# A change to a kernel

A Trainium2 kernel in Tile. Each change is traced through the code before it is run; then its result is given, and at the end why.

## The inputs

From the reference program:

~~~python
D_MODEL = 1024
BATCH = 1
SEQ = 256
DEPTH = 2
RMS_EPS = 1e-6
Q_BLOCK = 128
NEG_INF = -1e30
T5_BUCKETS = 32
T5_MAX_EXACT = T5_BUCKETS // 2
T5_MAX_DISTANCE = 1024
DIFF_HEADS = 4
DIFF_HEAD_DIM = 64
DIFF_QK_WIDTH = DIFF_HEADS * 2 * DIFF_HEAD_DIM
DIFF_V_WIDTH = DIFF_HEADS * 2 * DIFF_HEAD_DIM
MOBA_HEADS = 4
MOBA_HEAD_DIM = 128
MOBA_BLOCK = 256
MOBA_TOPK = 3
MOBA_Q_CHUNK = 32
MOBA_WIDTH = MOBA_HEADS * MOBA_HEAD_DIM
MLA_HEADS = 8
MLA_Q_RANK = 256
MLA_KV_RANK = 128
MLA_NOPE_DIM = 64
MLA_ROPE_DIM = 32
MLA_V_DIM = 64
MLA_WIDTH = MLA_HEADS * MLA_V_DIM
ROPE_THETA = 10000.0
N_BRANCH = 3
BRANCH_WIDTH = 512
N_BIAS_HEADS = DIFF_HEADS + MOBA_HEADS
D_FF = 4 * D_MODEL
IN_SPLITS = (DIFF_QK_WIDTH, DIFF_QK_WIDTH, DIFF_V_WIDTH,
             MOBA_WIDTH, MOBA_WIDTH, MOBA_WIDTH,
             MLA_Q_RANK, MLA_KV_RANK, MLA_ROPE_DIM,
             N_BRANCH * D_MODEL)
IN_OFFSETS = tuple(sum(IN_SPLITS[:i + 1]) for i in range(len(IN_SPLITS) - 1))
def setup_inputs(seed: int = 0) -> dict:
    key = jax.random.key(seed)
    ks = jax.random.split(key, 20)
    def nrm(k, shape, scale):
        return jax.random.normal(k, shape, jnp.float32) * scale
    x = nrm(ks[0], (BATCH, SEQ, D_MODEL), 1.0)
    offsets = jax.random.randint(ks[1], (BATCH, 1), 0, 4096, dtype=jnp.int32)
    positions = offsets + jnp.arange(SEQ, dtype=jnp.int32)[None, :]
    return {
        'x': x,
        'positions': positions,
        'rel_bias': nrm(ks[2], (T5_BUCKETS, N_BIAS_HEADS), 0.5),
        'norm_mix_pre': 1.0 + nrm(ks[3], (DEPTH, D_MODEL), 0.05),
        'norm_mix_post': 1.0 + nrm(ks[4], (DEPTH, D_MODEL), 0.05),
        'norm_mlp_pre': 1.0 + nrm(ks[5], (DEPTH, D_MODEL), 0.05),
        'norm_mlp_post': 1.0 + nrm(ks[6], (DEPTH, D_MODEL), 0.05),
        'w_in': nrm(ks[7], (DEPTH, D_MODEL, D_IN), D_MODEL ** -0.5),
        'diff_lambda': nrm(ks[8], (DEPTH, 4, DIFF_HEAD_DIM), 0.1),
        'diff_subln': 1.0 + nrm(ks[9], (DEPTH, 2 * DIFF_HEAD_DIM), 0.05),
        'mla_q_norm': 1.0 + nrm(ks[10], (DEPTH, MLA_Q_RANK), 0.05),
        'mla_w_uq': nrm(ks[11], (DEPTH, MLA_Q_RANK, MLA_HEADS * (MLA_NOPE_DIM + MLA_ROPE_DIM)), MLA_Q_RANK ** -0.5),
        'mla_kv_norm': 1.0 + nrm(ks[12], (DEPTH, MLA_KV_RANK), 0.05),
        'mla_w_ukv': nrm(ks[13], (DEPTH, MLA_KV_RANK, MLA_HEADS * (MLA_NOPE_DIM + MLA_V_DIM)), MLA_KV_RANK ** -0.5),
        'w_branch': nrm(ks[14], (DEPTH, N_BRANCH, BRANCH_WIDTH, D_MODEL), BRANCH_WIDTH ** -0.5),
        'w_out': nrm(ks[15], (DEPTH, D_MODEL, D_MODEL), D_MODEL ** -0.5),
        'w_up': nrm(ks[16], (DEPTH, D_MODEL, D_FF), D_MODEL ** -0.5),
        'w_down': nrm(ks[17], (DEPTH, D_FF, D_MODEL), D_FF ** -0.5),
    }
def setup_inputs(seed=0):
    import zlib
    import numpy as np
    out = dict(_drawn_inputs(seed))
    spreads = {}
    factors = {'mla_q_norm': 5.9, 'mla_kv_norm': 3.0}
    for name, (base, spread) in spreads.items():
        noise = np.random.default_rng([zlib.crc32(name.encode()), seed]).standard_normal(out[name].shape)
        drawn = base * np.exp(spread * noise) if base else spread * noise
        out[name] = __import__('jax').numpy.asarray(drawn.astype(out[name].dtype))
    for name, factor in factors.items():
        out[name] = (out[name] * factor).astype(out[name].dtype)
    return out
~~~

## The kernel

This version passes the check below. Parts that the changes do not touch are left out, as marked.

~~~python
import math
from contextlib import ExitStack
import concourse.bass as bass
import concourse.tile as tile
from concourse import mybir
from concourse.masks import make_identity
from concourse._compat import with_exitstack
F32 = mybir.dt.float32
BF16 = mybir.dt.bfloat16
F32R = mybir.dt.float32r
I32 = mybir.dt.int32
AF = mybir.ActivationFunctionType
OP = mybir.AluOpType
D = 1024
S = 256
DEPTH = 2
KT = D // 128
# ... lines 18 to 20 left out
OFF = dict(dq=0, dk=512, dv=1024, mq=1536, mk=2048, mv=2560, c=3072, g=3488)
# ... lines 22 to 25 left out
SIN_COEF = (1.0, -0.1666666716337204, 0.008333330973982811, -0.00019840845197904855,
            2.7524476990947733e-06, -2.3874981991411914e-08)
BUCKET_START = tuple(range(17)) + (21, 27, 35, 46, 59, 77, 99, 128, 166, 216)
@with_exitstack
def trunk(ctx: ExitStack, tc: tile.TileContext, x, positions, rel_bias, norm_mix_pre, norm_mix_post,
          norm_mlp_pre, norm_mlp_post, w_in, diff_lambda, diff_subln, mla_q_norm, mla_w_uq,
          mla_kv_norm, mla_w_ukv, w_branch, w_out, w_up, w_down, onehot, inv_freq, out):
    nc = tc.nc
    PSUM = bass.MemoryType.PSUM
    consts = ctx.enter_context(tc.tile_pool(name="consts", bufs=1))
    raws = ctx.enter_context(tc.tile_pool(name="raws", bufs=4))
    whi = ctx.enter_context(tc.tile_pool(name="whi", bufs=6))
# ... lines 38 to 45 stand in the diff
    p_acc = ctx.enter_context(tc.tile_pool(name="pacc", bufs=4, space=PSUM))
    p_mm = ctx.enter_context(tc.tile_pool(name="pmm", bufs=2, space=PSUM))
    p_tr = ctx.enter_context(tc.tile_pool(name="ptr", bufs=2, space=PSUM))
    def slab_tile(shape, name):
        return slab.tile(shape, F32, tag="slab", name=name)
    def slab_r(name):
# ... lines 52 to 59 stand in the diff
        return p_acc.tile([128, 512], F32, tag="acc", name=name)
    def mm_tile(name):
        return p_mm.tile([128, 512], F32, tag="mm", name=name)
    def tr_tile(name):
# ... lines 64 to 89 stand in the diff
        nc.scalar.activation(dst_hi, src, AF.Copy)
        nc.vector.tensor_tensor(dst_lo, src, dst_hi.bitcast(F32), op=OP.subtract)
    def chunk(src, nk, c, name, parts=None):
        n = nk * c
        raw = raws.tile([128, 1024], F32, tag="raw", name=f"raw_{name}")
        rv = raw[:, :n].rearrange("p (k c) -> p k c", k=nk)
        nc.sync.dma_start(rv, src)
        hi = whi.tile([128, 1024], F32R, tag="hi", name=f"hi_{name}")
        lo = wlo.tile([128, 1024], F32R, tag="lo", name=f"lo_{name}")
        if parts is None:
            split(hi[:, :n], lo[:, :n], raw[:, :n])
        else:
            at = 0
            for v in parts(raw):
                m = v.shape[1] * v.shape[2]
                o = [t[:, at:at + m].rearrange("p (a b) -> p a b", a=v.shape[1]) for t in (hi, lo)]
                split(o[0], o[1], v)
                at += m
        return [(hi[:, k * c:(k + 1) * c], lo[:, k * c:(k + 1) * c]) for k in range(nk)]
    def wslice(w2d, k0, nk, c0, c):
        return w2d[k0 * 128:(k0 + nk) * 128, c0:c0 + c].rearrange("(k p) c -> p k c", p=128)
    def load_t(w2d, c0, c, name, kts=KT):
        nk = 1024 // c
        r = []
        for k0 in range(0, kts, nk):
            r += chunk(wslice(w2d, k0, nk, c0, c), nk, c, f"{name}_{k0}")
        return r
    def load_f(w2d, c0, name, kts=KT):
        r = []
        for k0 in range(0, kts, 4):
            r += chunk(wslice(w2d, k0, 4, c0, 256), 4, 256, f"{name}_{k0}")
        return [[(h[:, b * 128:(b + 1) * 128], l[:, b * 128:(b + 1) * 128]) for h, l in r] for b in range(2)]
    def mm3(ps, stat, mov, first, last):
        (sh, sl), (mh, ml) = stat, mov
        nc.tensor.matmul(ps, sh, mh, start=first, stop=False)
        nc.tensor.matmul(ps, sh, ml, start=False, stop=False)
        nc.tensor.matmul(ps, sl, mh, start=False, stop=last)
    def mm_group(ps, stats, movs):
        n = len(stats)
        for i in range(n):
            mm3(ps, stats[i], movs[i], i == 0, i == n - 1)
    def toks(act, t):
        return [(h[:, t * 128:(t + 1) * 128], l[:, t * 128:(t + 1) * 128]) for h, l in act]
    def new_act(name):
# ... lines 134 to 157 stand in the diff
        tc.add_manual_dep(i.ins, before.ins.name,
                          mybir.DependencyInfo(mybir.DependencyClass.NoSync, mybir.DependencyReason.DATA),
                          reason="issue order of one engine")
    def load_post(w, l, before):
        t = slab_tile([128, D], "wpost")
        row = w[l]
# ... lines 164 to 170 stand in the diff
            nc.scalar.activation(junk, ps2[h][:], AF.Square, scale=1.0 / 32.0, accum_out=parts[:, h:h + 1])
            nc.vector.tensor_tensor(yw[:, h * 512:(h + 1) * 512], ps2[h][:],
                                    wpost[:, h * 512:(h + 1) * 512], op=OP.mult)
        v = small_tile("pnv", 1)
        nc.vector.tensor_scalar(v, parts[:, 0:1], parts[:, 1:2], EPS if eps_col is None else eps_col,
                                op0=OP.add, op1=OP.add)
        q = small_tile("pnq", 1)
# ... lines 178 to 184 stand in the diff
    rope_s = consts.tile([128, 2, 32], F32, name="rope_s")
# ... lines 186 to 198 stand in the diff
        scr = dram.tile([9, 384], F32, name="scr")
        nc.gpsimd.dma_start(scr, cb)
        a = scr[:]
        nc.gpsimd.dma_start(bias, bass.AP(tensor=a.tensor, offset=a.offset,
                                          ap=[[1, 128], [384, 9], [1, 256]]))
    def setup_rope():
        pi = consts.tile([128, 2], I32, name="posi")
        nc.gpsimd.dma_start(pi, positions.rearrange("o (t p) -> p (o t)", p=128))
        fr = consts.tile([128, 16], F32, name="freq")
        nc.gpsimd.dma_start(fr, bass.AP(tensor=inv_freq.tensor, offset=inv_freq.offset, ap=[[0, 128], [1, 16]]))
# ... lines 209 to 215 stand in the diff
            for j in range(2):
                V.tensor_scalar(ang[:, t, j, :], fr, pf[:, t:t + 1], None, op0=OP.mult)
        V.tensor_scalar(k[:, :, 0, :], ang[:, :, 0, :], 1.0 / math.pi, MAGIC, op0=OP.mult, op1=OP.add)
        V.tensor_scalar(k[:, :, 1, :], ang[:, :, 1, :], 1.0 / math.pi, 0.5, op0=OP.mult, op1=OP.add)
        V.tensor_scalar(k[:, :, 1, :], k[:, :, 1, :], MAGIC, None, op0=OP.add)
        V.tensor_scalar(k, k, MAGIC, None, op0=OP.subtract)
        V.tensor_scalar(d, k, 0.5, MAGIC, op0=OP.mult, op1=OP.add)
        V.tensor_scalar(d, d, MAGIC, 2.0, op0=OP.subtract, op1=OP.mult)
        V.tensor_tensor(d, k, d, op=OP.subtract)
        V.tensor_tensor(d, d, d, op=OP.mult)
        V.tensor_scalar(d, d, -2.0, 1.0, op0=OP.mult, op1=OP.add)
        V.tensor_scalar(k[:, :, 1, :], k[:, :, 1, :], 0.5, None, op0=OP.subtract)
        for c in PI_PARTS:
            V.scalar_tensor_tensor(ang, k, -c, ang, op0=OP.mult, op1=OP.add)
        V.tensor_tensor(z, ang, ang, op=OP.mult)
        V.tensor_scalar(y, z, SIN_COEF[5], SIN_COEF[4], op0=OP.mult, op1=OP.add)
        for c in SIN_COEF[3::-1]:
            V.tensor_tensor(y, y, z, op=OP.mult)
            V.tensor_scalar(y, y, c, None, op0=OP.add)
        V.tensor_tensor(y, y, ang, op=OP.mult)
        V.tensor_tensor(y, y, d, op=OP.mult)
        V.tensor_copy(rope_c[:, :, 0:16], y[:, :, 1, :])
        V.tensor_copy(rope_c[:, :, 16:32], y[:, :, 1, :])
# ... lines 239 to 249 stand in the diff
        nc.vector.tensor_reduce(dots, pv, axis=mybir.AxisListType.X, op=OP.add)
        nc.scalar.activation(dots, dots, AF.Exp)
        for l in range(DEPTH):
            li = 0.8 - 0.6 * math.exp(-0.3 * l)
            nc.vector.tensor_scalar(lam[:, l:l + 1], dots[:, 2 * l:2 * l + 1], dots[:, 2 * l + 1:2 * l + 2], li,
# ... lines 255 to 262 stand in the diff
            row = bias[:, brow, 0:c1 - c0]
            back = bass.AP(tensor=row.tensor, offset=row.offset + c1 - c0 - 1, ap=[row.ap[0], [-1, c1 - c0]])
            nc.vector.tensor_tensor_reduce(out=e[:, c0:c1], in0=ps[:, c0:c1], in1=back,
                                           scale=-1.0, scalar=3e38, op0=OP.add, op1=OP.min,
                                           accum_out=nm[:, qt:qt + 1])
            last_exp[0] = nc.scalar.activation(e[:, c0:c1], e[:, c0:c1], AF.Exp, bias=nm[:, qt:qt + 1],
                                               scale=-1.0, accum_out=sm[:, qt:qt + 1])
        return e, sm
    def scores(q, k):
        ps = acc_tile("sc")
        nc.tensor.matmul(ps[:, 0:128], q[:, 0:128], k[:, 0:128], start=True, stop=True)
        nc.tensor.matmul(ps[:, 128:384], q[:, 128:256], k, start=True, stop=True)
        return ps
    def transpose_p(p):
# ... lines 277 to 283 stand in the diff
        rs = small_tile("rs", 2, 6)
        nc.vector.reciprocal(rs, sm)
        nc.vector.tensor_scalar(e[:, 0:128], e[:, 0:128], rs[:, 0:1], None, op0=OP.mult)
        nc.vector.tensor_scalar(e[:, 128:384], e[:, 128:384], rs[:, 1:2], None, op0=OP.mult)
# ... lines 288 to 296 stand in the diff
        rr = small_tile("rr", 2, 2)
        epst = small_tile("epst", 2, 2)
        rb = consts.tile([128, 256], F32, tag="rb", name="rb", bufs=1)
        wc = []
        for k0 in range(0, KT, 2):
# ... lines 302 to 314 stand in the diff
        ckv = slab_r("ckv")
        rope = work.tile([128, 2, 9, 32], F32, tag="rope", name="rope", bufs=1)
        cns = []
        for t in range(2):
            pc = pcs[t]
            cs = small_tile("cs", 2)
            nc.scalar.activation(junk[:, 0:256], pc[:, 0:256], AF.Square, scale=1.0 / 16.0, accum_out=cs[:, 0:1])
            nc.scalar.activation(junk[:, 256:384], pc[:, 256:384], AF.Square, scale=128.0 ** -0.5,
                                 accum_out=cs[:, 1:2])
            cv = small_tile("cv", 2)
            nc.vector.tensor_scalar(cv, cs, epst[:, t:t + 1], None, op0=OP.add)
            cr = small_tile("cr", 2)
            rpow(cr, cv, 2)
            cn = prep_tile("cn", 384)
            nc.scalar.activation(cn[:, 0:256], pc[:, 0:256], AF.Copy, scale=cr[:, 0:1])
            nc.vector.tensor_scalar(cn[:, 256:384], pc[:, 256:384], cr[:, 1:2], None, op0=OP.mult)
            nc.vector.tensor_scalar(rope[:, t, 8, :], pc[:, 384:416], rr[:, t:t + 1], None, op0=OP.mult)
            cns.append(cn)
        prb = tr_tile("prb")
        for t in range(2):
            nc.tensor.transpose(prb[:, t * 128:(t + 1) * 128], rr[:, t:t + 1].to_broadcast([128, 128]), ident[:])
        nc.vector.tensor_copy(rb, prb[:, :256])
        rb2 = rb[:, None, :].to_broadcast([128, 2, 256])
        def v_proj(off, name):
            w = load_t(win, off, 512, f"{name}{l}")
            v = slab_tile([128, 2, 512], name)
            for t in range(2):
                ps = mm_tile(f"p{name}")
                mm_group(ps[:], toks(act, t), w)
                nc.scalar.activation(v[:, t, :], ps[:], AF.Copy, scale=rr[:, t:t + 1])
            return v
        def qk_proj(off_q, off_k, p, scale, name):
            r = slab_tile([128, 2, 2, 256], f"{name}{p}")
            for j, off in ((0, off_q), (1, off_k)):
                w = load_f(win, off + p * 256, f"{name}{l}{p}{j}")
                ps = mm_tile(f"p{name}")
                for b in range(2):
                    mm_group(ps[:, b * 256:(b + 1) * 256], w[b], act)
                nc.vector.scalar_tensor_tensor(r[:, j], ps.rearrange("p (b s) -> p b s", b=2),
                                               scale if j == 0 else 1.0, rb2, op0=OP.mult, op1=OP.mult)
            return r
        def latents():
            for t in range(2):
                cn = cns[t]
                p = tr_tile("pcn")
                for j in range(3):
                    nc.tensor.transpose(p[:, j * 128:(j + 1) * 128], cn[:, j * 128:(j + 1) * 128], ident[:])
                for j, (dst, b, col) in enumerate(((cq, 0, 32 + 2 * l), (cq, 1, 33 + 2 * l), (ckv, 0, 36 + l))):
                    hi = dst[:, 0, b, t * 128:(t + 1) * 128]
                    lo = dst[:, 1, b, t * 128:(t + 1) * 128]
                    src = p[:, j * 128:(j + 1) * 128]
                    nc.scalar.activation(hi, src, AF.Copy, scale=cols[:, col:col + 1])
                    nc.vector.scalar_tensor_tensor(lo, src, cols[:, col:col + 1], hi.bitcast(F32),
                                                   op0=OP.mult, op1=OP.subtract)
        dv = v_proj(OFF['dv'], "dv")
        dqk = [qk_proj(OFF['dq'], OFF['dk'], p, 0.125, "dqk") for p in range(2)]
        if l == 0:
            setup_bias()
            setup_lam()
            setup_rope()
        latents()
        o_a = []
        for p in range(2):
            ot = out_r(f"oa{p}")
# ... lines 379 to 388 stand in the diff
                nc.vector.scalar_tensor_tensor(ratio, ratio, lam[:, l:l + 1], s1, op0=OP.mult, op1=OP.mult)
                se = small_tile("se", 2)
                nc.gpsimd.tensor_tensor(se, s1, s1, op=OP.mult)
                nc.gpsimd.tensor_scalar(se, se, EPS, None, op0=OP.mult)
                for qt, sl in ((0, slice(0, 128)), (1, slice(128, 384))):
# ... lines 394 to 405 stand in the diff
                                         scale=128.0 ** -0.5, accum_out=ss[:, qt:qt + 1])
                nc.gpsimd.tensor_tensor(ss, ss, se, op=OP.add)
                sr = small_tile("sr", 2)
                rpow(sr, ss, 2)
# ... lines 410 to 416 stand in the diff
                nc.scalar.activation(hi, pt2[:, :256], AF.Copy, scale=subc[:, l:l + 1])
                nc.vector.scalar_tensor_tensor(lo, pt2[:, :256], subc[:, l:l + 1], hi.bitcast(F32),
                                               op0=OP.mult, op1=OP.subtract)
        mv = v_proj(OFF['mv'], "mv")
        mqk = [qk_proj(OFF['mq'], OFF['mk'], p, 128.0 ** -0.5, "mqk") for p in range(2)]
        o_b = []
# ... lines 423 to 437 stand in the diff
                        lambda raw: [raw[:, :768].rearrange("p (h c) -> p h c", c=96)[:, :, 0:64],
                                     raw[:, :768].rearrange("p (h c) -> p h c", c=96)[:, :, 64:96]])
        (ukv,) = chunk(mla_w_ukv[l].rearrange("p (o c) -> p o c", o=1), 1, 1024, f"ukv{l}",
                       lambda raw: [raw.rearrange("p (h c) -> p h c", c=128)[:, :, 0:64],
                                    raw.rearrange("p (h c) -> p h c", c=128)[:, :, 64:128]])
        acq = [(cq[:, 0, j, :], cq[:, 1, j, :]) for j in range(2)]
        akv = [(ckv[:, 0, 0, :], ckv[:, 1, 0, :])]
        sc = 96.0 ** -0.5
        lqk = {}
        def sub(pairs, c0, c):
            return [(h[:, c0:c0 + c], lo[:, c0:c0 + c]) for h, lo in pairs]
        prq = mm_tile("prq")
# ... lines 450 to 464 stand in the diff
            mm_group(pv[:], toks(akv, t), sub([ukv], 512, 512))
            nc.scalar.activation(vl[:, t, :], pv[:], AF.Copy)
        prt = tr_tile("prt")
# ... lines 468 to 477 stand in the diff
        nc.vector.tensor_copy(kr[:32], prk[:32, 0:256])
        o_c = []
        for p in range(2):
            g = p
            for par in range(2):
                lqk[g, par] = slab_tile([128, 2, 2, 256], f"lqk{g}{par}")
            pq = mm_tile("pqn")
            for j in range(2):
                mm_group(pq[:, j * 256:(j + 1) * 256], sub(uq, (2 * g + j) * 128, 128), acq)
            pk = mm_tile("pkn")
            for j in range(2):
                mm_group(pk[:, j * 256:(j + 1) * 256], sub([ukv], (2 * g + j) * 128, 128), akv)
            for par in range(2):
                qv = pq[par * 64:(par + 1) * 64].rearrange("p (j s) -> p j s", j=2)
                kv = pk[par * 64:(par + 1) * 64].rearrange("p (j s) -> p j s", j=2)
                nc.scalar.activation(lqk[g, par][0:64, 0], qv, AF.Copy, scale=sc)
                nc.vector.tensor_copy(lqk[g, par][0:64, 1], kv)
            for i in range(4):
                nc.vector.tensor_copy(lqk[g, i % 2][64:96, 0, i // 2, :],
                                      qr[32 * i:32 * i + 32, g * 256:(g + 1) * 256])
            for par in range(2):
# ... lines 499 to 523 stand in the diff
                for j in range(2):
# ... lines 525 to 541 stand in the diff
                    nc.gpsimd.tensor_tensor(m, m, r, op=OP.add)
            mv_ = m.rearrange("p (b s) -> p b s", b=2)
            nc.scalar.activation(mixed[d][:, 0], mv_, AF.Copy)
# ... lines 545 to 574 stand in the diff
        GN = D_FF // 512
        wu = w_up[l]
        us = {}
        relus = []
        def up(g):
            us[g] = [out_r(f"u{p}") for p in range(2)]
# ... lines 581 to 590 stand in the diff
                    for j in range(4):
                        nc.tensor.transpose(pt[:, j * 128:(j + 1) * 128], r[:, j * 128:(j + 1) * 128], ident[:])
                    for p in range(2):
                        hi = us[g][p][:, 0, :, t * 128:(t + 1) * 128]
                        lo = us[g][p][:, 1, :, t * 128:(t + 1) * 128]
# ... lines 596 to 609 stand in the diff
                nc.scalar.activation(hi, rv, AF.Square)
                nc.gpsimd.tensor_tensor(r, r, r, op=OP.mult)
                nc.vector.tensor_tensor(lo, rv, hi.bitcast(F32), op=OP.subtract)
        accs = []
        held = []
        wd = w_down[l]
        def down(g):
            if not accs:
                accs.extend([acc_tile(f"pd{t}{h}") for h in range(2)] for t in range(2))
            for j in range(4):
                k = g * 4 + j
                (w,) = chunk(wslice(wd, k, 1, 0, D), 1, D, f"wd{l}_{k}")
                a = (us[g][j // 2][:, 0, j % 2, :], us[g][j // 2][:, 1, j % 2, :])
                if g < GN - 1:
                    for t in range(2):
                        acc_rows(accs, a, w, k, t, k == 0, False)
                else:
                    held.append((k, w, a))
        up(0)
        nc.vector.tensor_tensor(ep, ms, ms, op=OP.mult)
        nc.vector.tensor_scalar(ep, ep, EPS, None, op0=OP.mult)
        wpost = load_post(norm_mlp_post, l, relus[0])
        for g in range(1, GN):
# ... lines 633 to 653 stand in the diff
def kernel(**inputs):
    import numpy as _np
    import concourse.bacc as _bacc
    import concourse.tile as _tile
    from concourse import mybir as _mybir
    from concourse.bass_utils import run_bass_kernel_spmd as _run
    onehot = _np.zeros((32, 256), _np.float32)
    for i in range(256):
        onehot[max(b for b, s in enumerate(BUCKET_START) if s <= i), i] = 1.0
    inv_freq = _np.float32(10000.0) ** (-_np.arange(16, dtype=_np.float32) * _np.float32(2.0) / _np.float32(32.0))
    nc = _bacc.Bacc("TRN2", target_bir_lowering=False, num_devices=1)
    arrays, args = {}, []
    for name in _INS + ['onehot', 'inv_freq']:
# ... lines 667 to 670 left out
        args.append(nc.dram_tensor(f"in_{name}_dram", a.shape, _mybir.dt.from_np(a.dtype), kind="ExternalInput").ap())
    args.append(nc.dram_tensor("out_0_dram", (1, S, D), F32, kind="ExternalOutput").ap())
# ... lines 673 to 676 left out
~~~

## The check

Each version is built for the chip and then run in the instruction-level simulator with its race detector on. The run must end, and the outputs must be finite and agree with the reference within bounds. A version can fail by a data race, a semaphore race, a deadlock, NaN or inf, wrong values, a read of memory that it has not written, or a refusal by the build. The simulator fills memory that was never written with NaN and refuses most reads of bytes that still belong to an earlier tile. Tile gives a tile its slot at its first write; tiles of one tag take their slots in the order in which the code first writes them, while other ready work may be reordered; a deadlock over slots is found when the kernel is built.

## Change 1, to the kernel above

~~~diff
--- before.py
+++ after.py
@@ -38,8 +38,8 @@
     wlo = ctx.enter_context(tc.tile_pool(name="wlo", bufs=6))
     slab = ctx.enter_context(tc.tile_pool(name="slab", bufs=14))
     souts = ctx.enter_context(tc.tile_pool(name="souts", bufs=6))
-    gpool = ctx.enter_context(tc.tile_pool(name="gates", bufs=8))
-    work = ctx.enter_context(tc.tile_pool(name="work", bufs=7))
+    gpool = ctx.enter_context(tc.tile_pool(name="gates", bufs=12))
+    work = ctx.enter_context(tc.tile_pool(name="work", bufs=1))
     prep = ctx.enter_context(tc.tile_pool(name="prep", bufs=3))
     small = ctx.enter_context(tc.tile_pool(name="small", bufs=4))
     dram = ctx.enter_context(tc.tile_pool(name="dram", bufs=1, space=bass.MemoryType.DRAM))
@@ -52,8 +52,8 @@
         return slab.tile([128, 2, 2, 256], F32R, tag="slab", name=name)
     def out_r(name):
         return souts.tile([128, 2, 2, 256], F32R, tag="souts", name=name)
-    def work_tile(name, n=512):
-        return work.tile([128, n], F32, tag="work", name=name)
+    def work_tile(name, tag, n, bufs):
+        return work.tile([128, n], F32, tag=tag, name=name, bufs=bufs)
     def prep_tile(name, n=512):
         return prep.tile([128, n], F32, tag="prep", name=name)
     def acc_tile(name):
@@ -64,26 +64,30 @@
         return p_tr.tile([128, 512], F32, tag="tr", name=name)
     def small_tile(name, n=2, bufs=4):
         return small.tile([128, n], F32, tag=name, name=name, bufs=bufs)
-    xs = [consts.tile([128, D], F32, name=f"x{t}") for t in range(2)]
-    for t in range(2):
-        nc.sync.dma_start(xs[t], x[0, t * 128:(t + 1) * 128, :])
+    n_rows = 16 + 16 + 4 + 2 + 2
+    rows0 = consts.tile([16, 128], F32, name="rows0")
+    rows1 = consts.tile([n_rows - 16, 128], F32, name="rows1")
+    nc.scalar.dma_start(rows0, norm_mix_pre.rearrange("l (k p) -> (l k) p", p=128))
     ident = consts.tile([128, 128], F32, name="ident")
     make_identity(nc, ident[:])
     halves = consts.tile([128, 8], F32, name="halves")
     nc.gpsimd.memset(halves, -0.5)
-    n_rows = 16 + 16 + 4 + 2 + 2
-    rows = consts.tile([n_rows, 128], F32, name="rows")
-    nc.scalar.dma_start(rows[0:16], norm_mix_pre.rearrange("l (k p) -> (l k) p", p=128))
-    nc.scalar.dma_start(rows[16:32], norm_mlp_pre.rearrange("l (k p) -> (l k) p", p=128))
-    nc.scalar.dma_start(rows[32:36], mla_q_norm.rearrange("l (k p) -> (l k) p", p=128))
-    nc.scalar.dma_start(rows[36:38], mla_kv_norm)
-    nc.scalar.dma_start(rows[38:40], diff_subln)
     junk = consts.tile([128, 512], BF16, name="junk")
+    x_keep = dram.tile([2, 128, D], F32, name="x_keep")
+    def load_x(t, src):
+        r = slab_tile([128, D], "x")
+        nc.sync.dma_start(r, src)
+        return r
+    def more_rows():
+        nc.scalar.dma_start(rows1[0:16], norm_mlp_pre.rearrange("l (k p) -> (l k) p", p=128))
+        nc.scalar.dma_start(rows1[16:20], mla_q_norm.rearrange("l (k p) -> (l k) p", p=128))
+        nc.scalar.dma_start(rows1[20:22], mla_kv_norm)
+        nc.scalar.dma_start(rows1[22:24], diff_subln)
     cols = consts.tile([128, n_rows], F32, name="cols")
-    def setup_cols():
-        p = tr_tile("pcols")
-        nc.tensor.transpose(p[:, :n_rows], rows[:], ident[:n_rows, :n_rows])
-        nc.vector.tensor_copy(cols, p[:, :n_rows])
+    def setup_cols(rows, at, n):
+        p = acc_tile("pcols")
+        nc.tensor.transpose(p[:, :n], rows[:], ident[:n, :n])
+        nc.vector.tensor_copy(cols[:, at:at + n], p[:, :n])
     def rpow(o, v, n):
         nc.gpsimd.tensor_tensor(o, v, halves[:, :n], op=OP.pow)
     def split(dst_hi, dst_lo, src):
@@ -134,24 +138,27 @@
         return [slab_r(f"{name}{p}") for p in range(4)]
     def act_views(tiles):
         return [(tiles[k // 2][:, 0, k % 2, :], tiles[k // 2][:, 1, k % 2, :]) for k in range(KT)]
-    def transpose_in(tiles, t, wcol):
+    def transpose_in(tiles, xt, t, wcol):
         for half in range(2):
             p = tr_tile("pin")
             for j in range(4):
                 k = half * 4 + j
-                nc.tensor.transpose(p[:, j * 128:(j + 1) * 128], xs[t][:, k * 128:(k + 1) * 128], ident[:])
+                nc.tensor.transpose(p[:, j * 128:(j + 1) * 128], xt[:, k * 128:(k + 1) * 128], ident[:])
+            f = prep_tile("xt")
             for j in range(4):
                 k = half * 4 + j
-                hi = tiles[k // 2][:, 0, k % 2, t * 128:(t + 1) * 128]
-                lo = tiles[k // 2][:, 1, k % 2, t * 128:(t + 1) * 128]
-                src = p[:, j * 128:(j + 1) * 128]
-                nc.scalar.activation(hi, src, AF.Copy, scale=cols[:, wcol + k:wcol + k + 1])
-                nc.vector.scalar_tensor_tensor(lo, src, cols[:, wcol + k:wcol + k + 1], hi.bitcast(F32),
-                                               op0=OP.mult, op1=OP.subtract)
-    def mean_square(t, ms):
+                nc.scalar.activation(f[:, j * 128:(j + 1) * 128], p[:, j * 128:(j + 1) * 128], AF.Copy,
+                                     scale=cols[:, wcol + k:wcol + k + 1])
+            for j in range(2):
+                h = tiles[half * 2 + j]
+                src = f[:, j * 256:(j + 1) * 256].rearrange("p (b s) -> p b s", b=2)
+                hi, lo = h[:, 0, :, t * 128:(t + 1) * 128], h[:, 1, :, t * 128:(t + 1) * 128]
+                nc.vector.tensor_copy(hi, src)
+                nc.vector.tensor_tensor(lo, src, hi.bitcast(F32), op=OP.subtract)
+    def mean_square(xt, ms):
         parts = small_tile("msp", 2)
         for h in range(2):
-            nc.scalar.activation(junk, xs[t][:, h * 512:(h + 1) * 512], AF.Square, scale=1.0 / 32.0,
+            nc.scalar.activation(junk, xt[:, h * 512:(h + 1) * 512], AF.Square, scale=1.0 / 32.0,
                                  accum_out=parts[:, h:h + 1])
         nc.vector.tensor_scalar(ms, parts[:, 0:1], parts[:, 1:2], EPS, op0=OP.add, op1=OP.add)
     def order_after(i, before):
@@ -164,7 +171,7 @@
         i = nc.scalar.dma_start(t, bass.AP(tensor=row.tensor, offset=row.offset, ap=[[0, 128], [1, D]]))
         order_after(i, before)
         return t
-    def post_norm(t, ps2, wpost, eps_col):
+    def post_norm(xt, ps2, wpost, eps_col):
         parts = small_tile("pnp", 2)
         yw = slab_tile([128, D], "yw")
         for h in range(2):
@@ -178,7 +185,7 @@
         rpow(q, v, 1)
         for h in range(2):
             s = slice(h * 512, (h + 1) * 512)
-            nc.vector.scalar_tensor_tensor(xs[t][:, s], yw[:, s], q[:, 0:1], xs[t][:, s],
+            nc.vector.scalar_tensor_tensor(xt[:, s], yw[:, s], q[:, 0:1], xt[:, s],
                                            op0=OP.mult, op1=OP.add)
     bias = consts.tile([128, 9, 256], F32, name="bias")
     rope_c = consts.tile([128, 2, 32], F32, name="rope_c")
@@ -186,13 +193,13 @@
     lam = consts.tile([128, DEPTH], F32, name="lam")
     subc = consts.tile([128, DEPTH], F32, name="subc")
     def setup_bias():
-        oh = work_tile("oh", 256)[:32]
+        oh = prep_tile("oh", 256)[:32]
         nc.gpsimd.dma_start(oh, onehot)
         tab = consts.tile([32, 8], F32, name="tab")
         nc.gpsimd.dma_start(tab, rel_bias)
         p = tr_tile("pbias")
         nc.tensor.matmul(p[:8, :256], tab[:], oh[:], start=True, stop=True)
-        cb = work_tile("cb", 384)[:9]
+        cb = prep_tile("cb", 384)[:9]
         nc.gpsimd.memset(cb[:, 0:127], NEG)
         nc.gpsimd.memset(cb[:, 127:384], 0.0)
         nc.vector.tensor_copy(cb[:8, 127:383], p[:8, :256])
@@ -209,7 +216,7 @@
         pf = consts.tile([128, 2], F32, name="posf")
         nc.vector.tensor_copy(pf, pi)
         def rt(name):
-            return work_tile(name, 64).rearrange("p (t j f) -> p t j f", t=2, j=2)
+            return consts.tile([128, 64], F32, name=name).rearrange("p (t j f) -> p t j f", t=2, j=2)
         ang, k, z, y, d = rt("ang"), rt("rk"), rt("rz"), rt("ry"), rt("rd")
         V = nc.vector
         for t in range(2):
@@ -239,11 +246,11 @@
         V.tensor_scalar(rope_s[:, :, 0:16], y[:, :, 0, :], -1.0, None, op0=OP.mult)
         V.tensor_copy(rope_s[:, :, 16:32], y[:, :, 0, :])
     def setup_lam():
-        lv = work_tile("lamv")
+        lv = prep_tile("lamv")
         nc.gpsimd.dma_start(lv, bass.AP(tensor=diff_lambda.tensor, offset=diff_lambda.offset,
                                         ap=[[0, 128], [1, DEPTH * 256]]))
         v4 = lv.rearrange("p (g two d) -> p g two d", two=2, d=64)
-        pr = work_tile("lamp", 256)
+        pr = prep_tile("lamp", 256)
         pv = pr.rearrange("p (g d) -> p g d", d=64)
         nc.vector.tensor_tensor(pv, v4[:, :, 0, :], v4[:, :, 1, :], op=OP.mult)
         dots = consts.tile([128, 2 * DEPTH], F32, name="dots")
@@ -255,8 +262,8 @@
                                     op0=OP.subtract, op1=OP.add)
             nc.vector.tensor_scalar(subc[:, l:l + 1], cols[:, 38 + l:39 + l], -(1.0 - li), None, op0=OP.mult)
     last_exp = [None]
-    def softmax(ps, brow, tag):
-        e = work_tile(f"e{tag}", 384)
+    def softmax(ps, brow):
+        e = work_tile("e", "e", 384, 6)
         nm = small_tile("nm", 2, 6)
         sm = small_tile("sm", 2, 6)
         for qt, (c0, c1) in enumerate(((0, 128), (128, 384))):
@@ -277,7 +284,7 @@
         ps = tr_tile("ppt")
         for j in range(3):
             nc.tensor.transpose(ps[:, j * 128:(j + 1) * 128], p[:, j * 128:(j + 1) * 128], ident[:])
-        pt = work_tile("pt", 384)
+        pt = work_tile("pt", "pt", 384, 2)
         nc.scalar.activation(pt, ps[:, :384], AF.Copy)
         return pt
     def normalize_p(e, sm):
@@ -288,9 +295,7 @@
     def av_f(ps, pt, v0, v1):
         nc.tensor.matmul(ps, v0, pt[:, 0:256], start=True, stop=False)
         nc.tensor.matmul(ps[:, 128:256], v1, pt[:, 256:384], start=False, stop=True)
-    tiles = new_act("h")
-    w_next = None
-    def mixer(l, tiles):
+    def mixer(l, xs, tiles):
         act = act_views(tiles)
         win = w_in[l]
         ms = small_tile("ms", 2, 2)
@@ -302,13 +307,13 @@
             wc += chunk(wslice(win, k0, 2, OFF['c'], CW), 2, CW, f"c{l}_{k0}")
         pcs = []
         for t in range(2):
-            transpose_in(tiles, t, l * KT)
             pc = mm_tile("pc")
             mm_group(pc[:, :CW], toks(act, t), wc)
             pcs.append(pc)
-            mean_square(t, ms[:, t:t + 1])
-            if l == 0 and t == 0:
-                pass
+            mean_square(xs[t], ms[:, t:t + 1])
+        if l == 0:
+            more_rows()
+            setup_cols(rows1, 16, n_rows - 16)
         rpow(rr, ms, 2)
         nc.vector.tensor_scalar(epst, ms, EPS, None, op0=OP.mult)
         cq = slab_r("cq")
@@ -379,10 +384,11 @@
             o_a.append(ot)
             for hh in range(2):
                 h = 2 * p + hh
-                es = []
+                es, pss = [], []
                 for c in range(2):
                     ps = scores(dqk[p][c * 64:(c + 1) * 64, 0, hh, :], dqk[p][c * 64:(c + 1) * 64, 1, hh, :])
-                    es.append(softmax(ps, h, c))
+                    pss.append(ps)
+                    es.append(softmax(ps, h))
                 (e1, s1), (e2, s2) = es
                 ratio = small_tile("ratio", 2)
                 nc.vector.reciprocal(ratio, s2)
@@ -394,12 +400,12 @@
                     nc.vector.scalar_tensor_tensor(e1[:, sl], e2[:, sl], ratio[:, qt:qt + 1], e1[:, sl],
                                                    op0=OP.mult, op1=OP.subtract)
                 pt = transpose_p(e1)
-                po = tr_tile("pod")
+                po = pss[0]
                 vs = slice(h * 128, (h + 1) * 128)
                 nc.tensor.matmul(po[:, 0:128], pt[:, 0:128], dv[:, 0, vs], start=True, stop=True)
                 nc.tensor.matmul(po[:, 128:256], pt[:, 128:256], dv[:, 0, vs], start=True, stop=False)
                 nc.tensor.matmul(po[:, 128:256], pt[:, 256:384], dv[:, 1, vs], start=False, stop=True)
-                os_ = work_tile("os", 256)
+                os_ = work_tile("os", "os", 256, 2)
                 ss = small_tile("ss", 2)
                 for qt in range(2):
                     nc.scalar.activation(os_[:, qt * 128:(qt + 1) * 128], po[:, qt * 128:(qt + 1) * 128], AF.Square,
@@ -410,7 +416,7 @@
                 for qt in range(2):
                     nc.vector.tensor_scalar(os_[:, qt * 128:(qt + 1) * 128], po[:, qt * 128:(qt + 1) * 128],
                                             sr[:, qt:qt + 1], None, op0=OP.mult)
-                pt2 = tr_tile("pot")
+                pt2 = pss[1]
                 for qt in range(2):
                     nc.tensor.transpose(pt2[:, qt * 128:(qt + 1) * 128], os_[:, qt * 128:(qt + 1) * 128], ident[:])
                 hi, lo = ot[:, 0, hh, :], ot[:, 1, hh, :]
@@ -423,15 +429,15 @@
         for p in range(2):
             ot = out_r(f"ob{p}")
             o_b.append(ot)
-            po = acc_tile("pob")
             for hh in range(2):
                 h = 2 * p + hh
-                e, sm = softmax(scores(mqk[p][:, 0, hh, :], mqk[p][:, 1, hh, :]), 4 + h, 0)
+                ps = scores(mqk[p][:, 0, hh, :], mqk[p][:, 1, hh, :])
+                e, sm = softmax(ps, 4 + h)
                 normalize_p(e, sm)
                 pt = transpose_p(e)
                 vs = slice(h * 128, (h + 1) * 128)
-                av_f(po[:, hh * 256:(hh + 1) * 256], pt, mv[:, 0, vs], mv[:, 1, vs])
-            split_out(ot, po)
+                av_f(ps[:, :256], pt, mv[:, 0, vs], mv[:, 1, vs])
+                split_out(ot, hh, ps)
         uq = []
         for k in range(2):
             uq += chunk(mla_w_uq[l][k * 128:(k + 1) * 128, :].rearrange("p (o c) -> p o c", o=1), 1, 768, f"uq{l}{k}",
@@ -450,15 +456,17 @@
         for t in range(2):
             mm_group(prq[:, t * 256:(t + 1) * 256], toks(acq, t), sub(uq, 512, 256))
         nc.scalar.activation(rope[:, :, 0:8, :], prq.rearrange("p (t h c) -> p t h c", t=2, c=32), AF.Copy)
-        rot = work.tile([128, 2, 9, 32], F32, tag="rot", name="rot", bufs=1)
+        rots = []
         for t in range(2):
             ca = rope_c[:, t, None, :].to_broadcast([128, 9, 32])
             s0 = rope_s[:, t, None, 0:16].to_broadcast([128, 9, 16])
             s1 = rope_s[:, t, None, 16:32].to_broadcast([128, 9, 16])
-            nc.gpsimd.tensor_tensor(rot[:, t, :, 0:16], rope[:, t, :, 16:32], s0, op=OP.mult)
-            nc.gpsimd.tensor_tensor(rot[:, t, :, 16:32], rope[:, t, :, 0:16], s1, op=OP.mult)
+            rot = prep_tile("rot", 288).rearrange("p (h c) -> p h c", c=32)
+            rots.append(rot)
+            nc.gpsimd.tensor_tensor(rot[:, :, 0:16], rope[:, t, :, 16:32], s0, op=OP.mult)
+            nc.gpsimd.tensor_tensor(rot[:, :, 16:32], rope[:, t, :, 0:16], s1, op=OP.mult)
             nc.gpsimd.tensor_tensor(rope[:, t], rope[:, t], ca, op=OP.mult)
-            nc.gpsimd.tensor_tensor(rot[:, t], rot[:, t], rope[:, t], op=OP.add)
+            nc.gpsimd.tensor_tensor(rot, rot, rope[:, t], op=OP.add)
         vl = slab_tile([128, 2, 512], "vl")
         for t in range(2):
             pv = mm_tile("pvl")
@@ -468,10 +476,10 @@
         for t in range(2):
             for g in range(2):
                 nc.tensor.transpose(prt[:, g * 256 + t * 128:g * 256 + (t + 1) * 128],
-                                    rot[:, t, 4 * g:4 * g + 4, :].rearrange("p h c -> p (h c)"), ident[:])
+                                    rots[t][:, 4 * g:4 * g + 4, :].rearrange("p h c -> p (h c)"), ident[:])
         prk = tr_tile("prk")
         for t in range(2):
-            nc.tensor.transpose(prk[:32, t * 128:(t + 1) * 128], rot[:, t, 8, :], ident[:])
+            nc.tensor.transpose(prk[:32, t * 128:(t + 1) * 128], rots[t][:, 8, :], ident[:])
         qr = prep_tile("qr")
         nc.scalar.activation(qr, prt[:], AF.Copy, scale=sc)
         kr = prep_tile("kr", 256)
@@ -499,25 +507,24 @@
                 nc.vector.tensor_copy(lqk[g, par][64:96, 1], kr[:32, None, 0:256].to_broadcast([32, 2, 256]))
             ot = out_r(f"oc{p}")
             o_c.append(ot)
-            po = acc_tile("poc")
             for hh in range(2):
-                pts = []
+                hs = []
                 for par in range(2):
-                    h = 4 * p + 2 * hh + par
                     qk = lqk[p, par]
-                    e, sm = softmax(scores(qk[0:96, 0, hh, :], qk[0:96, 1, hh, :]), 8, par)
+                    ps = scores(qk[0:96, 0, hh, :], qk[0:96, 1, hh, :])
+                    e, sm = softmax(ps, 8)
                     normalize_p(e, sm)
-                    pts.append((h, transpose_p(e)))
-                for par in range(2):
-                    h, pt = pts[par]
+                    hs.append((4 * p + 2 * hh + par, ps, e))
+                po = hs[0][1]
+                for par, (h, _, e) in enumerate(hs):
+                    pt = transpose_p(e)
                     vs = slice(h * 64, (h + 1) * 64)
-                    av_f(po[par * 64:(par + 1) * 64, hh * 256:(hh + 1) * 256], pt, vl[:, 0, vs], vl[:, 1, vs])
-            split_out(ot, po)
+                    av_f(po[par * 64:(par + 1) * 64, :256], pt, vl[:, 0, vs], vl[:, 1, vs])
+                split_out(ot, hh, po)
         sig_after = last_exp[0]
         branches = [[(o[j // 2][:, 0, j % 2, :], o[j // 2][:, 1, j % 2, :]) for j in range(4)] for o in (o_a, o_b, o_c)]
-        mixed = new_act("mixed")
+        gs = {}
         for d in range(4):
-            gs = []
             for b in range(3):
                 w = load_f(win, OFF['g'] + b * D + d * 256, f"g{l}{b}{d}")
                 pg = mm_tile("pg")
@@ -525,17 +532,19 @@
                     mm_group(pg[:, j * 256:(j + 1) * 256], w[j], act)
                 gt = gpool.tile([128, 2, 256], F32, tag="g", name="g")
                 nc.vector.tensor_tensor(gt, pg.rearrange("p (b s) -> p b s", b=2), rb2, op=OP.mult)
-                gs.append(gt)
+                gs[b, d] = gt
+        mixed = new_act("mixed")
+        for d in range(4):
             m = None
             for b in range(3):
-                i = nc.scalar.activation(gs[b][:], gs[b][:], AF.Sigmoid)
+                i = nc.scalar.activation(gs[b, d][:], gs[b, d][:], AF.Sigmoid)
                 order_after(i, sig_after)
                 w = load_f(w_branch[l, b], d * 256, f"br{l}{b}{d}", kts=4)
                 pb = acc_tile("pb")
                 for j in range(2):
                     mm_group(pb[:, j * 256:(j + 1) * 256], w[j], branches[b])
-                r = work_tile("br")
-                nc.vector.tensor_tensor(r, pb[:], gs[b].rearrange("p b s -> p (b s)"), op=OP.mult)
+                r = prep_tile("br")
+                nc.vector.tensor_tensor(r, pb[:], gs[b, d].rearrange("p b s -> p (b s)"), op=OP.mult)
                 if m is None:
                     m = r
                 else:
@@ -545,30 +554,33 @@
             nc.vector.tensor_tensor(mixed[d][:, 1], mv_, mixed[d][:, 0].bitcast(F32), op=OP.subtract)
         wpost = load_post(norm_mix_post, l, sig_after)
         mact = act_views(mixed)
-        out_proj(w_out[l], mact, KT, f"wo{l}", wpost, [None, None])
-    def split_out(ot, po):
-        v = po.rearrange("p (b s) -> p b s", b=2)
-        nc.scalar.activation(ot[:, 0], v, AF.Copy)
-        nc.vector.tensor_tensor(ot[:, 1], v, ot[:, 0].bitcast(F32), op=OP.subtract)
+        xs = [load_x(t, x[0, t * 128:(t + 1) * 128, :] if l == 0 else x_keep[t]) for t in range(2)]
+        return out_proj(l, w_out[l], mact, wpost, xs)
+    def split_out(ot, b, po):
+        nc.scalar.activation(ot[:, 0, b], po[:, :256], AF.Copy)
+        nc.vector.tensor_tensor(ot[:, 1, b], po[:, :256], ot[:, 0, b].bitcast(F32), op=OP.subtract)
     def acc_rows(accs, acts, w, k, t, first, last):
         for h in range(2):
             wh = (w[0][:, h * 512:(h + 1) * 512], w[1][:, h * 512:(h + 1) * 512])
             mm3(accs[t][h][:], toks([acts], t)[0], wh, first, last)
-    def out_proj(w2d, act, kts, name, wpost, eps_cols):
+    def out_proj(l, w2d, act, wpost, xs):
+        tiles = new_act("h2")
         accs = [[acc_tile(f"po{t}{h}") for h in range(2)] for t in range(2)]
         held = []
-        for k in range(kts):
-            (w,) = chunk(wslice(w2d, k, 1, 0, D), 1, D, f"{name}_{k}")
-            if k < kts - 4:
+        for k in range(KT):
+            (w,) = chunk(wslice(w2d, k, 1, 0, D), 1, D, f"wo{l}_{k}")
+            if k < KT - 4:
                 for t in range(2):
                     acc_rows(accs, act[k], w, k, t, k == 0, False)
             else:
                 held.append((k, w))
         for t in range(2):
             for k, w in held:
-                acc_rows(accs, act[k], w, k, t, False, k == kts - 1)
-            post_norm(t, accs[t], wpost, eps_cols[t])
-    def mlp(l, tiles):
+                acc_rows(accs, act[k], w, k, t, False, k == KT - 1)
+            post_norm(xs[t], accs[t], wpost, None)
+            transpose_in(tiles, xs[t], t, 16 + l * KT)
+        return xs, tiles
+    def mlp(l, xs, tiles):
         act = act_views(tiles)
         ms = small_tile("ms2", 2, 2)
         ep = small_tile("ep", 2, 2)
@@ -581,10 +593,9 @@
             if g == 0:
                 w = load_t(wu, 0, 512, f"up{l}")
                 for t in range(2):
-                    transpose_in(tiles, t, 16 + l * KT)
                     ps = mm_tile("pu")
                     mm_group(ps[:], toks(act, t), w)
-                    r = work_tile("r")
+                    r = prep_tile("r")
                     relus.append(nc.scalar.activation(r, ps[:], AF.Relu))
                     nc.gpsimd.tensor_tensor(r, r, r, op=OP.mult)
                     pt = tr_tile("put")
@@ -596,14 +607,14 @@
                         src = pt[:, p * 256:(p + 1) * 256].rearrange("p (b s) -> p b s", b=2)
                         nc.scalar.activation(hi, src, AF.Copy)
                         nc.vector.tensor_tensor(lo, src, hi.bitcast(F32), op=OP.subtract)
-                    mean_square(t, ms[:, t:t + 1])
+                    mean_square(xs[t], ms[:, t:t + 1])
                 return
             for p in range(2):
                 w = load_f(wu, g * 512 + p * 256, f"up{l}{g}{p}")
                 ps = mm_tile("pu")
                 for j in range(2):
                     mm_group(ps[:, j * 256:(j + 1) * 256], w[j], act)
-                r = work_tile("r")
+                r = prep_tile("r")
                 nc.scalar.activation(r, ps[:], AF.Relu)
                 rv = r.rearrange("p (b s) -> p b s", b=2)
                 hi, lo = us[g][p][:, 0], us[g][p][:, 1]
@@ -633,21 +644,25 @@
             up(g)
             down(g - 1)
         down(GN - 1)
+        nxt = new_act("h") if l + 1 < DEPTH else None
         for t in range(2):
             for k, w, a in held:
                 acc_rows(accs, a, w, k, t, False, k == D_FF // 128 - 1)
-            post_norm(t, accs[t], wpost, ep[:, t:t + 1])
-            if l == DEPTH - 1:
-                for h in range(2):
-                    nc.sync.dma_start(out[0, t * 128:(t + 1) * 128, h * 512:(h + 1) * 512],
-                                      xs[t][:, h * 512:(h + 1) * 512])
-    setup_cols()
+            post_norm(xs[t], accs[t], wpost, ep[:, t:t + 1])
+            dst = x_keep[t] if l + 1 < DEPTH else out[0, t * 128:(t + 1) * 128, :]
+            for h in range(2):
+                nc.sync.dma_start(dst[:, h * 512:(h + 1) * 512], xs[t][:, h * 512:(h + 1) * 512])
+            if l + 1 < DEPTH:
+                transpose_in(nxt, xs[t], t, (l + 1) * KT)
+        return xs, nxt
+    xs = [load_x(t, x[0, t * 128:(t + 1) * 128, :]) for t in range(2)]
+    tiles = new_act("h")
+    setup_cols(rows0, 0, 16)
+    for t in range(2):
+        transpose_in(tiles, xs[t], t, 0)
     for l in range(DEPTH):
-        if l:
-            tiles = new_act("h")
-        mixer(l, tiles)
-        tiles = new_act("h2")
-        mlp(l, tiles)
+        xs, tiles = mixer(l, xs, tiles)
+        xs, tiles = mlp(l, xs, tiles)
 _INS = ['x', 'positions', 'rel_bias', 'norm_mix_pre', 'norm_mix_post', 'norm_mlp_pre', 'norm_mlp_post',
         'w_in', 'diff_lambda', 'diff_subln', 'mla_q_norm', 'mla_w_uq', 'mla_kv_norm', 'mla_w_ukv',
         'w_branch', 'w_out', 'w_up', 'w_down']
~~~

### Trace

1. Hunks in order.
   - Pools: `gates` goes from 8 to 12 bufs; `work` is split into tags `e` (6), `pt` (2) and `os` (2).
   - Constants: `xs` leaves consts and becomes slab tiles, `rows` splits into `rows0`/`rows1`, and `x_keep` in DRAM is new. `setup_cols` uses an `acc` bank.
   - `transpose_in` goes through a prep tile `xt`. `mean_square` and `post_norm` take `xt`.
   - `oh`, `cb`, `lamv`, `lamp`, `rot`, `br` and `r` move to tag `prep` (3 bufs). The `rt` tiles go to consts.
   - Attention outputs reuse the score banks, and `split_out` works per half.
   - All 12 gates come before `mixed`. x is reloaded before `out_proj`; `out_proj` and `mlp` transpose for the next stage.

2. Space in bytes per partition. `work` before: 7×2048 plus `rope` and `rot` at 2304 each = 18944. After: 6×1536 + 2×1536 + 2×1024 + 2304 = 16640, so −2304. Gates +8192, x tiles −8192, rows +512, five `rt` tiles +1280. The sum is −512. No growth, and PSUM stays at 4+2+2 = 8 banks.

3. `cols`. `setup_cols(rows0, 0, 16)` fills columns 0..15, which `transpose_in(..., 0)` and `(l + 1) * KT` = 8 read. `more_rows` fills rows 0..15, 16..19, 20..21 and 22..23 of a 24-row tile, all 24. `setup_cols(rows1, 16, 24)` makes columns 16..39. Readers are 32+2l, 33+2l, 36+l, 38+l and 16+l·8, the same numbers as before, and `setup_cols(rows1...)` precedes `latents`, `setup_lam` and `out_proj` in the code. Every column has a writer first.

4. `transpose_in` indices. For half=1, j=1: `f[:, 256:512]` holds k=6 and k=7, and `tiles[3]` with b=0,1 is k//2=3, k%2=0,1. For half=0, j=0: k=0,1 go to `tiles[0]`. The source and destination shapes are [128,2,128]. Does VectorE writing F32R leave a consistent pair? `lo` was already a VectorE write into F32R in `split`, and here `lo` is `src` minus the stored `hi`, so the pair adds up to `src` to within the precision of `lo`. Operands are in SBUF and legal.

5. Slab, 14 slots, first writes in order: x0, x1, h0..3 (6), dv, dqk0, dqk1 (9), cq, ckv (11), mv, mqk0, mqk1 (14). Next, `vl` needs a freed slot: x0 ends with `mean_square(xs[t], ...)`. `lqk00` takes x1; the other three lqk tiles need dv, dqk0 and dqk1, which end with differential attention, itself needing no new slab. `mixed` 0..3 need four: mv, mqk0, mqk1, cq, ckv and lqk tiles end before them.
   At the end of the mixer: mixed 4 + wpost 1 + x 2 + yw 1 + h2 4 + yw 1 = 13, below 14, with h released by the gates. The MLP tail: x 2, h2 released after the last `up`, wpost, two yw, nxt 4 = 9, or 13 with h2 still held. Layer 1 starts with x 2 + h 4 and goes the same way. No wait runs back to a later write.

6. Prep, 3 slots, layer 0. `cn0` and `cn1` live until `latents()`, which stands after `setup_lam()`. `oh` takes the third slot; its matmul frees it for `cb`; the DMA to `scr` frees that for `lamv`. `lamp` then finds cn0, cn1 and lamv all held, and its own instruction reads `lamv`. Is that a deadlock? The slot must come from cn0, whose last readers are the `pcn` transposes. They need `cn`, `ident` and a `tr` bank: `prb` and `pbias` precede in that tag and are evacuated by `nc.vector.tensor_copy(rb, ...)` and `nc.vector.tensor_copy(cb[:8, ...])`, neither waiting on `lamp`. No operand in `latents` comes from `setup_lam`, and no prep tile is written there. Ready work may be scheduled ahead, so the transposes of cn0 go first and `lamp` gets its slot. `nc.tensor.transpose(p[:, j * 128:(j + 1) * 128], cn[...` closes it, narrowly.

7. Prep elsewhere. `rots` 0 and 1 plus `qr` make 3; `kr` is written after the `prk` transposes, the last readers of `rots`, so slots free. In the branch loop `m` and one `r` are live, with one spare. `xt` dies within its half. MLP `r`: one per t or p. No cycle.

8. Gates: 12 tiles `gs[b, d]`, 12 slots, all written before any is consumed; the next layer's 12 wait for the products of this one, which do not need them. Weights: `uq` and `ukv` hold 3 of 6 hi/lo slots and end before the gates; `held` takes 4 of 6 in `out_proj`, and `transpose_in` there uses no weight slot.

9. Reused score banks. Differential: `po = pss[0]` is written after `transpose_p(e1)`, which follows both softmaxes, so VectorE has read the scores. Columns 0:128 are a complete group before the start at 128:256 clears bits; by the Trainium skill's PSUM page only bits, not data, are cleared, and 0:128 receives no further add. `pt2 = pss[1]` holds two transposes, no accumulation. Two live tiles per head of four `acc` banks.
   MoBA: `av_f(ps[:, :256])` starts over all 256 columns, then adds at 128:256; stale score bits are cleared by that start.
   MLA: `po = hs[0][1]`; par 0 writes partitions 0..63 and par 1 64..127, different quadrants, so each start clears only its own, as the same page states. Both heads' softmaxes precede. `split_out(ot, hh, po)` writes `ot[:, 0, hh]`, all 256 columns, and both hh fill the tile.

10. Work tags: `e` needs two at once, six given; `pt` and `os` are consumed in the head. Each tile is written over the range later read: 384 and 256 columns.

11. Residual. Layer 0 reloads `x` unaltered, then `post_norm` updates it; `transpose_in` in `out_proj` and `mean_square(xs[t])` in the MLP read the updated tile, before the MLP's own update. The MLP stores both halves to `x_keep[t]`, and layer 1 loads `x_keep[t]` by a Tile-tracked DRAM tile, so the DMA pair gets a semaphore wait. Layer 1's first `mean_square` reads the MLP's returned tiles. The last layer stores to `out` and returns None, unused. Epsilon stays None for the mixer and `ep[:, t:t + 1]` for the MLP.

12. Weighing. No wrong index, unwritten read or illegal operand was found. The riskiest new access is `lamp` in the three-slot prep tag with both `cn` tiles held; the `pcn` transposes, independent of it, release a slot. If a fault remains it would be a slot deadlock there. The forecast is that the version passes.

Verdict before the run: it passes the check (chance of passing: 85 in 100).

### Result

The version passed the check.

## Why change 1 passed

A near version read memory that it had not written, or went out of bounds:

~~~text
RuntimeError: Attempt to read data for sbuf tensor cols_108 (id: 11) accessed memory that's uninitialized
~~~

From that version to this one:

~~~diff
--- before.py
+++ after.py
@@ -658,8 +658,7 @@
     xs = [load_x(t, x[0, t * 128:(t + 1) * 128, :]) for t in range(2)]
     tiles = new_act("h")
+    setup_cols(rows0, 0, 16)
     for t in range(2):
         transpose_in(tiles, xs[t], t, 0)
-        if t == 0:
-            setup_cols(rows0, 0, 16)
     for l in range(DEPTH):
         xs, tiles = mixer(l, xs, tiles)
~~~

The place where it could most easily break is the first use of `cols`. `transpose_in(tiles, xs[t], t, 0)` scales every block by `cols[:, wcol + k:wcol + k + 1]`, so with `wcol` 0 it reads columns 0 to 7. Their one writer is `nc.vector.tensor_copy(cols[:, at:at + n], p[:, :n])` inside `setup_cols(rows0, 0, 16)`, which here stands before the loop over `t`.

The rule comes from the code and the language: dependencies are drawn from the order in which instructions are traced, so a read traced before its writer gets no wait on it; at best the later write waits for the read. The near version called `setup_cols` after the trip t = 0, so that trip read columns nothing had written. Its message names exactly that tensor, `cols_108`, as uninitialized; the two versions differ only in that call's place. The message does not name the reading instruction; likely it is the ScalarE copy in that trip.

Before the change the no-argument `setup_cols()` ran before `mixer`, which then held the first transposes (`mlp` held the others). Columns 16 to 39 keep the same order: `setup_cols(rows1, 16, n_rows - 16)` stands in `mixer` ahead of `latents()`, `setup_lam()` and `out_proj`.

The trace in hindsight. Step 3 decided the point that the near version broke: it lists columns 0..15 and 16..39 with their readers. It states "Every column has a writer first" but quotes the order only for `rows1`; for `rows0` the order against the loop over `t` is left to the reader. Step 2's sum recounts: −2304 + 8192 − 8192 + 512 + 1280 = −512 bytes. The pass settles step 6's doubt for the build: `lamp` did get a slot. It also settles that the build takes the slab and gate counts of steps 5 and 8. The bank reuse of step 9 ran clean in the simulator; on a chip it is not run.

To carry over. When one setup call is split or moved among the first uses of the tile it fills, list for each column range the first reader in traced order and check that its writer is traced before it, including the first trip of a loop.
